# A change to a kernel

A Trainium2 kernel in raw Bass. Each change is traced through the code before it is run; then its result is given, and at the end why.

## The inputs

From the reference program:

~~~python
D_MODEL = 1024
BATCH = 1
SEQ = 256
DEPTH = 2
HEAD_DIM = 64
N_HEADS_A = 8
N_HEADS_B = 8
N_KV_B = 2
GQA_GROUP = N_HEADS_B // N_KV_B
DILATED_BRANCHES = ((128, 1), (512, 4), (2048, 16))
SWA_WINDOW = 128
BLK = 128
ROPE_THETA = 10000.0
D_FF = 3584
N_EXPERTS = 8
TOP_K = 2
RMS_EPS = 1e-5
WIDTH_A = N_HEADS_A * HEAD_DIM
WIDTH_B = N_HEADS_B * HEAD_DIM
KV_WIDTH_B = N_KV_B * HEAD_DIM
MIX_WIDTH = WIDTH_A + WIDTH_B
IN_SIZES = (WIDTH_A, WIDTH_A, WIDTH_A, WIDTH_B, KV_WIDTH_B, KV_WIDTH_B)
IN_WIDTH = sum(IN_SIZES)
IN_SPLITS = tuple(int(c) for c in np.cumsum(IN_SIZES)[:-1])
N_DENSE = (DEPTH + 1) // 2
N_MOE = DEPTH // 2
DEPTH_2 = 1
CTX_LEN = 256
GRID_W = 64
N_HEADS = 8
D_ATTN = N_HEADS * 2 * HEAD_DIM
D_HYENA = D_MODEL
SHORT_CONV = 3
FILTER_EMB = 33
FILTER_ORDER = 64
DECAY_TARGET = 1e-2
FAST_DECAY_PCT = 0.3
SLOW_DECAY_PCT = 1.5
D_FF_2 = 2816
Q_BLOCK = 128
N_MOD = 9
N_PROJ = 3 * D_HYENA + 3 * D_ATTN + 2 * D_MODEL
EPS = 1e-6
_drawn_inputs = setup_inputs
def setup_inputs(seed=0):
    out = dict(first_inputs(seed))
    for name, value in second_inputs(seed + 1).items():
        if name != "x":
            out[name + "_2"] = value
    return out
def setup_inputs(seed=0):
    import zlib
    import numpy as np
    out = dict(_drawn_inputs(seed))
    spreads = {}
    factors = {'mix_norm_a': 3.757,
     'mix_norm_b': 3.913,
     'sinks': 4.783,
     'ffn_norm': 3.191,
     'final_norm': 2.795,
     'b_ada_2': 3.733,
     'norm_g_2': 4.8,
     'hy_conv_b_2': 36.881,
     'filt_b1_2': 4.479,
     'filt_b2_2': 4.377,
     'filt_b3_2': 3.135,
     'filt_freq_2': 8.0,
     'lambda_k1_2': 24.632,
     'subln_g_2': 64.0,
     'lambda_q2_2': 3.835,
     'lambda_k2_2': 6.613}
    for name, (base, spread) in spreads.items():
        noise = np.random.default_rng([zlib.crc32(name.encode()), seed]).standard_normal(out[name].shape)
        drawn = base * np.exp(spread * noise) if base else spread * noise
        out[name] = jnp.asarray(drawn.astype(out[name].dtype))
    for name, factor in factors.items():
        out[name] = (out[name] * factor).astype(out[name].dtype)
    return out
~~~

## The kernel

This version passes the check below. Parts that the changes do not touch are left out, as marked.

~~~python
import math
from contextlib import ExitStack
import numpy as np
import concourse.bass as bass
from concourse import mybir
F32 = mybir.dt.float32
F32R = mybir.dt.float32r
I32 = mybir.dt.int32
U32 = mybir.dt.uint32
ALU = mybir.AluOpType
ACT = mybir.ActivationFunctionType
X = mybir.AxisListType.X
P = 128
SEQ = 256
D = 1024
# ... lines 16 to 21 left out
NE = 8
QKV = 2304
BW = 512
FB = 256
# ... lines 26 to 36 left out
def shape_constants():
# ... lines 38 to 59 left out
    first = {k: v for k, v in parts.items()}
# ... lines 61 to 80 left out
    wt = np.full(L, 2.0)
# ... lines 82 to 100 left out
    def pack(ps):
        at, cols, off = {}, [], 0
        for n, m in ps.items():
# ... lines 104 to 109 left out
def build(nc, t, out, AT1, N1, AT2, N2):
    ctx = ExitStack()
    with ctx:
        def sb(name, shape, dt=F32):
            return ctx.enter_context(nc.sbuf_tensor(name, shape, dt))
        def sem(name):
            return ctx.enter_context(nc.semaphore(name))
# ... lines 117 to 122 left out
        ringB = sb("ringB", [P, 2, FB // P, D])
# ... lines 124 to 161 left out
            n = int(np.prod(shape))
            assert off + n <= AR_N, (off, n)
            v = arena[:, off:off + n]
            if len(shape) == 1:
                return v
            if len(shape) == 2:
                return v.rearrange("p (a b) -> p a b", a=shape[0])
            return v.rearrange("p (a b c) -> p a b c", a=shape[0], b=shape[1])
        vec_row = arow[:, :, :].rearrange("p w n -> p (w n)")
        qkv = ar(0, TILES, QKV)
        qr = ar(4608, TILES, 14 * P)
        qkT = ar(8192, 14, SEQ)
        S = [ar(11776, 4, 384), ar(16896, 4, 384)]
        PT = ar(13312, 4, 384)
        O = ar(14848, TILES, D)
        xgT = ar(0, KC, P)
        ye = ar(1024, D)
        sel = ar(2048, TILES, P)
        selg = ar(2304, TILES, P)
        selgT = ar(2560, TILES, P)
        chosen = ar(2816, TILES, NE)
        KF = ar(0, 5, D)
        c2 = ar(5120, N2)
        H0 = 5120 + N2
        hs, hd, ha = ar(H0, TILES, D), ar(H0 + 2048, TILES, D), ar(H0 + 4096, TILES, D)
        flt = ar(H0 + 6144, 1024)
        decay = ar(H0 + 6144 + 1024, D)
        H0 -= D
        x0T, uT = ar(H0, KC, SEQ), ar(H0 + 2048, KC, SEQ)
        utok = ar(H0 + 4096, TILES, D)
        Y = ar(H0 + 6144, 4, D)
        assert H0 + 6144 + 4096 <= AR_N
        YH = ar(0, TILES, D)
        V2 = ar(2048, 4, D)
        qT2 = ar(6144 + 256, KC, SEQ)
        kT2 = ar(8192 + 256, KC, 2 * SEQ)
        kraw = ar(12288 + 256, 4, D)
        qraw = ar(16384 + 256, TILES, D)
        E2 = ar(12288 + 256, 2, 2, 512)
        PT2 = ar(12288 + 256 + 2048, 2, 512)
        O2 = qraw
        SGh, SGd = ringB[:, 0, :, :], ringB[:, 1, :, :]
        Kc, Vc = gateG[:, 0:2, :], cs
        YD = ar(2048, TILES, D)
        def kv_dst(tt, n, cols):
            return kraw[:, tt, n * BW:n * BW + cols] if n < 2 else V2[:, tt, (n - 2) * BW:(n - 2) * BW + cols]
        def qk_dst(q):
            c, who = q // 3, q % 3
            return qT2[:, c, :] if who == 0 else kT2[:, c, (who - 1) * SEQ:who * SEQ]
        ps = ctx.enter_context(nc.psum_tensor("ps", [P, 8, 512], F32))
        def k1(name):
            o, n = AT1[name]
            return c1[:, o:o + n]
        def k2(name):
            o, n = AT2[name]
            return c2[:, o:o + n]
        ident = k1("ident")
        ones = k1("ones")
        consts_in, vecs_in, x_in, ctx_in, rows_in = (sem(n) for n in ("consts_in", "vecs_in", "x_in", "ctx_in", "rows_in"))
# ... lines 221 to 226 stand in the diff
        row_copied, spread, spread_copied, gain_in, pool_step, mods_ready = (sem(n) for n in ("row_copied", "spread", "spread_copied", "gain_in", "pool_step", "mods_ready"))
        act_step, dve_step = sem("act_step"), sem("dve_step")
        ang_ready, table_ready = sem("ang_ready"), sem("table_ready")
        x_ready = sem("x_ready")
        nrm_std, nrm_xn, nt_tp, nt_act, nt_dve = (sem(n) for n in ("nrm_std", "nrm_xn", "nt_tp", "nt_act", "nt_dve"))
        pj_act, pj_dve = sem("pj_act"), sem("pj_dve")
        silu_done, h_ready, tp_done, hdT_ready, down_done, acc_free = (sem(n) for n in ("silu_done", "h_ready", "tp_done", "hdT_ready", "down_done", "acc_free"))
        A_high, A_split = sem("A_high"), sem("A_split")
        B_high, B_low = sem("B_high"), sem("B_low")
        hd_high = sem("hd_high")
        xs_high, xs_split, xr_high, xr_split, xg_high, xg_split = (sem(n) for n in ("xs_high", "xs_split", "xr_high", "xr_split", "xg_high", "xg_split"))
        gcol_ready = sem("gcol_ready")
        rope_ready, qt_tp, qt_act, qt_dve = (sem(n) for n in ("rope_ready", "qt_tp", "qt_act", "qt_dve"))
        sc_done, nm_ready, e_ready, p_ready = (sem(n) for n in ("sc_done", "nm_ready", "e_ready", "p_ready"))
        pt_done, pt_act, pt_dve, pv_done, o_done = (sem(n) for n in ("pt_done", "pt_act", "pt_dve", "pv_done", "o_done"))
        rt_done, rt_ready, rt_exp = sem("rt_done"), sem("rt_ready"), sem("rt_exp")
        slot_mm, most_ready, col_ready, sel_ready, selg_ready = (sem(n) for n in ("slot_mm", "most_ready", "col_ready", "sel_ready", "selg_ready"))
        gathered, xg_ready, selg_tp, selgT_ready, mixed_back, added = (sem(n) for n in ("gathered", "xg_ready", "selg_tp", "selgT_ready", "mixed_back", "added"))
        f_mm, f_arg, f_sin, f_dec, f_h = (sem(n) for n in ("f_mm", "f_arg", "f_sin", "f_dec", "f_h"))
        k_mm, k_copied, rn_mm = sem("k_mm"), sem("k_copied"), sem("rn_mm")
        z_used, ut_tp, ut_copied, u_mm, y_ready, i_mm, i_used = (sem(n) for n in ("z_used", "ut_tp", "ut_copied", "u_mm", "y_ready", "i_mm", "i_used"))
        lam_ready, sl_sq, sl_std = sem("lam_ready"), sem("sl_sq"), sem("sl_std")
        s2_mm, s2_max, s2_exp, s2_p, s2_tp, s2_pt, s2_pv, s2_o = (sem(n) for n in ("s2_mm", "s2_max", "s2_exp", "s2_p", "s2_tp", "s2_pt", "s2_pv", "s2_o"))
        gates_open = sem("gates_open")
        y_mixed = sem("y_mixed")
        out_done = sem("out_done")
        a, b, s, f, ja, jd, q, xc = 0, 0, 0, 0, 0, 0, 0, 0
        ph = {}
        A_LANDED, TILES_THROUGH, landed, through = [], [], [[0, 0], [0, 0]], 0
        SPLIT = {}
        def take(nb, loads, tiles):
            nonlocal a, through
            for _ in range(nb):
                landed[a % 2][0] += 16 * loads
                A_LANDED.append(landed[a % 2][0])
                through += tiles
                TILES_THROUGH.append(through)
                a += 1
        def proj(name, nb, tiles=2, by="both"):
            nonlocal ja, jd
            ph[name] = dict(a=a, nb=nb, ja=ja, jd=jd, td=through, tiles=tiles, by=by)
            take(nb, 1, tiles)
            ja += {"both": nb * tiles // 2, "act": nb * tiles, "dve": 0}[by]
# ... lines 270 to 276 stand in the diff
            xc += 1 if times == 1 else 0
            b += nb * times
            s += nb * TILES * times
            f += times
        def ada(l):
            ph[f"ada{l}"] = dict(a=a, td=through)
            take(NADA // 2, 1, 1)
        proj("in0", 5)
        ada(0)
        proj("out0", 2, by="dve")
        ffn("dense", NB1)
        proj("in1", 5)
        ada(1)
        proj("out1", 2, by="dve")
        ffn("moe", NB1, NE)
        ffn("ff0c", NB2)
        ffn("ff0x", NB2)
        proj("kvc", 4, by="act")
        ph["z"] = dict(a=a, nb=6, td=through)
        take(6, 1, 4)
        proj("hyo", 2)
        proj("q2", 2)
        proj("kv2", 4)
        proj("gt2", 4, by="act")
        proj("dao", 2, by="dve")
        proj("wo", 2)
        ffn("ff1", NB2)
        NORMS = ["attn0", "mix0", "ffn0", "attn1", "mix1", "ff0c", "ffn1", "ff0x", "mixc", "mixx", "ff1"]
        call = {n: i for i, n in enumerate(NORMS)}
        XR = {n: i + 1 for i, n in enumerate(["out0", "dense", "out1", "moe", "final", "ff0c", "ff0x", "mixer", "ff1"])}
        SQ = {n: i + 1 for i, n in enumerate(["attn0", "mix0", "ffn0", "attn1", "mix1", "ff0c", "ffn1", "final", "ff0x", "ff0c_out", "mixc",
                                              "ff0x_out", "mixx", "wo_out", "ff1", "ff1_out"])}
        COL_OF = {m: j for j, m in enumerate((0, 1, 3, 4, 6, 7))}
        GATE_OF = {2: ((0, 0), (1, 1)), 5: ((2, 0),), 8: ((3, 0),)}
        UNITS = [1 if n // 2 in COL_OF else len(GATE_OF[n // 2]) for n in range(NADA)]
        def units_before(n):
            return sum(UNITS[:n])
        VROWS = (120, 96, 72)
        def qk_bank(c):
            return (2, 3, 0, 1)[c % 4] if c < 8 else 2 + c % 2
        def pairs(eng, nb, first=0, straight=False):
            lo, hi = first // 2, nb // 2
            if straight:
                for n in range(2 * lo, 2 * hi):
                    yield n, n // 2, n % 2
            elif hi - lo > 1:
                with eng.Fori(lo, hi) as i:
                    for u in range(2):
                        yield i * 2 + u, i, u
            elif hi - lo == 1:
                for u in range(2):
                    yield 2 * lo + u, lo, u
            if nb % 2:
                yield nb - 1, nb // 2, 0
        def blocks(eng, nb, body, head=1):
            m = (nb - 1) // 2
            for i in range(head):
                body(i, 0, False)
                body(i, 1, False)
            with eng.Fori(head, m) as i:
# ... lines 337 to 342 left out
        def thru(p, T, e, i, u, tt, back=0):
            return ffn_count(p, T, e, i, u, tt, back) + (p["td"] - p["s"])
        def started(v):
            return not isinstance(v, int) or v > 0
# ... lines 347 to 357 left out
                ins.then_inc(self.sm, 1)
                self.n += 1
                self.eng.wait_ge(self.sm, self.n)
        block = ctx.enter_context(nc.Block())
        @block.sync
        def _(sp):
            w2d = lambda ap: ap.rearrange("(k p) n -> p k n", p=P)
            def half_free(a, h):
                if a - 2 in SPLIT:
                    sp.wait_ge(A_split, 2 * SPLIT[a - 2] + h + 1)
                elif h == 0:
                    sp.wait_ge(A_lo_free, a - 1)
                else:
                    sp.wait_ge(tile_done, TILES_THROUGH[a - 2])
            def load_A(a, n, w, width=BW, first=0):
                v = w2d(w)
                for h in range(2):
                    if a >= 2:
                        half_free(a, h)
                    sl = slice(4 * h, 4 * h + 4)
                    sp.dma_start(ringA[:, a % 2, sl, 0:width], v[:, sl, bass.ds(n * BW + first, width)]).then_inc(A_full[a % 2][h], 16)
            def load_proj(p, w, first=0):
                for n in range(p["nb"]):
                    load_A(p["a"] + n, n, w, first=first)
            def load_ffn(p, wg, wu, wd, e=0):
                nb = p["nb"]
                vd = wd.rearrange("(k p) n -> p k n", p=P)
                def A(n, i, u):
                    a0 = p["a"] + u
                    for h in range(2):
                        if isinstance(i, int) and i == 0 and a0 - 2 not in SPLIT:
                            half_free(a0, h)
                        else:
                            sp.wait_ge(A_split, e * (2 * nb) + i * 4 + (2 * (p["q"] + u) - 3 + h))
                        sl = slice(4 * h, 4 * h + 4)
                        sp.dma_start(ringA[:, a0 % 2, sl, 0:FB], w2d(wg)[:, sl, bass.ds(n * FB, FB)]).then_inc(A_full[a0 % 2][h], 16)
                        sp.dma_start(ringA[:, a0 % 2, sl, FB:BW], w2d(wu)[:, sl, bass.ds(n * FB, FB)]).then_inc(A_full[a0 % 2][h], 16)
                def B(n, i, u):
                    b0 = p["b"] + u
                    v = e * nb + i * 2 + (b0 - 1)
                    if started(v):
                        sp.wait_ge(B_low, v)
                    sp.dma_start(ringB[:, b0 % 2, :, :], vd[:, bass.ds(n * 2, 2), :]).then_inc(B_full[b0 % 2], 16)
                A(0, 0, 0)
                A(1, 0, 1)
                B(0, 0, 0)
                A(2, 1, 0)
                B(1, 0, 1)
                A(3, 1, 1)
                B(2, 1, 0)
                with sp.Fori(2, nb // 2) as i:
                    A(i * 2, i, 0)
                    B(i * 2 - 1, i - 1, 1)
                    A(i * 2 + 1, i, 1)
                    B(i * 2, i, 0)
                m = nb // 2
                if nb % 2:
                    A(nb - 1, m, 0)
                    B(nb - 2, m - 1, 1)
# ... lines 417 to 423 stand in the diff
                    g, up = wg(e), wu(e)
                    for h in range(2):
                        if isinstance(e, int) and isinstance(i, int) and i == 0:
                            half_free(a0, h)
                        else:
                            sp.wait_ge(A_split, e * (2 * nb) + i * 4 + (2 * (p["q"] + u) - 3 + h))
# ... lines 430 to 456 stand in the diff
            for n, r in rows:
                sp.dma_start(vst[at:at + r, 0, :], t[n].rearrange("(r q) -> r q", q=P)).then_inc(vecs_in, 16)
                at += r
            sp.dma_start(vst[0:72, 1, :], t["hy_conv_w_2"].rearrange("(r q) -> r q", q=P)).then_inc(vecs_in, 16)
            sp.dma_start(vst[72:96, 1, :], t["hy_conv_b_2"].rearrange("(r q) -> r q", q=P)).then_inc(vecs_in, 16)
            sp.dma_start(vst[0:72, 2, :], t["b_ada_2"].rearrange("(r q) -> r q", q=P)).then_inc(vecs_in, 16)
            sp.dma_start(c1[:, :], t["const1"]).then_inc(consts_in, 16)
            sp.dma_start(x[:, :, :], t["x"].rearrange("(t p) n -> p t n", p=P)).then_inc(x_in, 16)
            sp.dma_start(posi[:, :], t["positions"].rearrange("(t p) -> p t", p=P), allow_slow_non_contiguous=True).then_inc(x_in, 16)
            for l in range(2):
                wi = t["w_in"][l * D:(l + 1) * D, :]
                p = ph[f"in{l}"]
                for n in range(5):
                    load_A(p["a"] + n, n, wi, FB if n == 4 else BW)
                    if l == 0 and n == 1:
                        sp.dma_start(fnrow[:, :], t["final_norm"].partition_broadcast(P)).then_inc(rows_in, 16)
                        sp.dma_start(sinkr[:, :, :].rearrange("p a b -> p (a b)"), t["sinks"].partition_broadcast(P)).then_inc(rows_in, 16)
                        sp.dma_start(rout[:, :, :], w2d(t["router"])).then_inc(rows_in, 16)
                        sp.dma_start(cs[:, :, :], t["ctx_2"].rearrange("(t p) n -> p t n", p=P)).then_inc(ctx_in, 16)
                for n in range(NADA // 2):
                    load_A(ph[f"ada{l}"]["a"] + n, NADA // 2 * l + n, t["w_ada_2"])
                load_proj(ph[f"out{l}"], t["w_out"][l * D:(l + 1) * D, :])
# ... lines 479 to 485 stand in the diff
            kvc = lambda n: load_A(ph["kvc"]["a"] + n, n % 2, t["w_in_2"], first=(5 if n < 2 else 4) * D)
            kvc(0)
            kvc(1)
            sp.wait_ge(x_ready, XR["ff0x"])
            sp.dma_start(c2[:, :], t["const2"]).then_inc(c2_in, 16)
            sp.dma_start(flt[0:33, 0:64], t["filt_w1_2"]).then_inc(filt_in, 16)
            sp.dma_start(flt[0:64, 64:128], t["filt_w2_2"]).then_inc(filt_in, 16)
            sp.dma_start(flt[0:64, 128:192], t["filt_w3_2"]).then_inc(filt_in, 16)
            for n, nm in enumerate(("filt_b1_2", "filt_b2_2", "filt_b3_2", "filt_freq_2")):
                sp.dma_start(flt[0:64, 192 + n:193 + n], t[nm].rearrange("(p o) -> p o", o=1), allow_slow_non_contiguous=True).then_inc(filt_in, 16)
            kvc(2)
            sp.wait_ge(nt_tp, 8 * (call["mixx"] + 1))
            sp.dma_start(xn[0:64, :, :].rearrange("p a b -> p (a b)"), t["filt_w4_2"]).then_inc(w4_in, 16)
            kvc(3)
            load_proj(ph["z"], t["w_in_2"])
            load_proj(ph["hyo"], t["w_hy_out_2"])
            sp.wait_ge(i_used, KC)
            for n, nm in enumerate(("lambda_q1_2", "lambda_k1_2", "lambda_q2_2", "lambda_k2_2")):
                sp.dma_start(small[:, 64 * n:64 * n + 64], t[nm].partition_broadcast(P)).then_inc(rope2_in, 16)
            sp.dma_start(small[:, 256:384], t["subln_g_2"].partition_broadcast(P)).then_inc(rope2_in, 16)
            o = AT2["cos2"][0]
            sp.dma_start(arena[:, 6144:6400], t["const2"][:, o:o + 256]).then_inc(rope2_in, 16)
            load_proj(ph["q2"], t["w_in_2"], 3 * D)
            load_proj(ph["kv2"], t["w_in_2"], 4 * D)
            load_proj(ph["gt2"], t["w_in_2"], 6 * D)
            load_proj(ph["dao"], t["w_da_out_2"])
            load_proj(ph["wo"], t["w_o_2"])
            sp.wait_ge(y_mixed, 4)
            load_ffn(ph["ff1"], t["w_ff_in_2"][D:2 * D, 0:FF2], t["w_ff_in_2"][D:2 * D, FF2:2 * FF2], t["w_ff_out_2"][FF2:2 * FF2, :])
            sp.wait_ge(x_ready, XR["ff1"])
            sp.dma_start(out.rearrange("(t p) n -> p t n", p=P), x[:, :, :]).then_inc(out_done, 16)
            sp.wait_ge(out_done, 16)
        @block.tensor
        def _(pe):
            mm = nc.tensor.matmul
            tr = nc.tensor.transpose
            def norm(c):
                for k in range(KC):
                    if k == 0:
                        pe.wait_ge(nrm_xn, c + 1)
                    if k >= 2:
                        ev = nt_act if k % 2 == 0 else nt_dve
                        pe.wait_ge(ev, 4 * c + k // 2)
                    for tt in range(TILES):
                        last = tr(ps[:, 2 + k % 2, tt * P:(tt + 1) * P], xn[:, tt, k * P:(k + 1) * P], ident)
                    last.then_inc(nt_tp, 1)
            def norm_ready(c):
                pe.wait_ge(nt_act, 4 * (c + 1))
                pe.wait_ge(nt_dve, 4 * (c + 1))
            def project(p, lhs, bank=lambda u, tt: 4 + 2 * u + tt, last_cols=BW, between=None):
                nb, T = p["nb"], p["tiles"]
                if p["ja"]:
                    pe.wait_ge(pj_act, p["ja"])
                    pe.wait_ge(pj_dve, p["jd"])
                for n, i, u in pairs(pe, nb, straight=not p["ja"]):
                    a0 = p["a"] + u
                    cols = last_cols if nb % 2 and isinstance(n, int) and n == nb - 1 else BW
                    for tt in range(T):
                        if not (isinstance(n, int) and n < 2):
# ... lines 545 to 554 left out
            def feed(p, lhs, T, e=0, ready=None, xsm=None, after=None, head=1, leads=True, drains=True):
# ... lines 556 to 584 left out
                def down(i, u):
                    first = isinstance(i, int) and i == 0 and u == 0
                    for tt in range(T):
# ... lines 588 to 591 left out
                        if tt == 0:
                            pe.wait_ge(B_low, e * nb + i * 2 + (p["b"] + u + 1))
# ... lines 594 to 614 left out
            moe = ph["moe"]
# ... lines 616 to 625 left out
            def scatter(e, tt):
                if tt == 0:
                    pe.wait_ge(selgT_ready, e + 1)
                    pe.wait_ge(acc_free, e + (moe["f"] + 1))
# ... lines 630 to 636 left out
            def expert(e):
# ... lines 638 to 648 left out
                feed(moe, lambda l, tt, k: xgs[:, l, k, :], 1, e, 2 * e + 1, xg_split, after, head=2, leads=first, drains=final)
# ... lines 650 to 788 left out
            with pe.If(pe.value_load(most[0:1, 0:1], min_val=0, max_val=SEQ) < CAP + 1):
                gather(0)
                expert(0)
                with pe.Fori(1, NE - 1) as e:
# ... lines 793 to 796 left out
            with pe.Else():
                with pe.Fori(0, NE - 1) as e:
                    feed(moe, split_stream, 2, e, 1, xr_split)
                feed(moe, split_stream, 2, NE - 1, 1, xr_split)
            feed(ph["ff0c"], split_stream, 2, ready=2 * ph["ff0c"]["xc"] + 1, xsm=xs_split)
            norm(call["ff0x"])
            feed(ph["ff0x"], split_stream, 2, ready=2 * ph["ff0x"]["xc"] + 1, xsm=xs_split)
# ... lines 804 to 955 left out
                for q in range(4):
                    last = tr(ps[:, 2, q * P:(q + 1) * P], E2[:, n % 2, 0, q * P:(q + 1) * P], ident)
                last.then_inc(s2_tp, 1)
                gates_part(n)
                pe.wait_ge(s2_pt, n + 1)
                if n:
                    pe.wait_ge(s2_o, n)
                for q in range(4):
                    last = mm(ps[:, 0, 0:P], PT2[:, n % 2, q * P:(q + 1) * P], (V2 if q < 2 else Vc)[:, q % 2, h * P:(h + 1) * P], start=q == 0, stop=q == 3)
                last.then_inc(s2_pv, 1)
            for c in range(KC):
                if c == 0:
                    pe.wait_ge(sl_std, 2)
                q = 24 + c
                pe.wait_ge(qt_act if q % 2 == 0 else qt_dve, 14 + q // 2)
                for tt in range(TILES):
                    last = tr(ps[:, 2 + q % 2, tt * P:(tt + 1) * P], O2[:, tt, c * P:(c + 1) * P], ident)
                last.then_inc(qt_tp, 1)
            pe.wait_ge(qt_act, 30)
            pe.wait_ge(qt_dve, 30)
            project(ph["dao"], lambda tt, k: hcT[:, k, tt * P:(tt + 1) * P])
            for c in range(KC):
                if c % 4 == 0:
                    pe.wait_ge(y_mixed, c // 2 + 2)
                q = 32 + c
                pe.wait_ge(qt_act if q % 2 == 0 else qt_dve, 14 + q // 2)
                for tt in range(TILES):
                    last = tr(ps[:, 2 + q % 2, tt * P:(tt + 1) * P], YH[:, tt, c * P:(c + 1) * P], ident)
                last.then_inc(qt_tp, 1)
            pe.wait_ge(qt_act, 34)
            pe.wait_ge(qt_dve, 34)
            project(ph["wo"], lambda tt, k: hcT[:, k, tt * P:(tt + 1) * P])
            norm(call["ff1"])
            feed(ph["ff1"], split_stream, 2, ready=2 * ph["ff1"]["xc"] + 1, xsm=xs_split)
        @block.gpsimd
        def _(pool):
            G = nc.gpsimd
            ch = Chain(pool, pool_step)
            pool.wait_ge(vt_copied, 1)
            pool.wait_ge(spread_copied, units_before(NADA))
            for m, j in COL_OF.items():
                last = G.tensor_tensor(modT[:, j, :, :], modT[:, j, :, :], vcol[:, 2, 8 * m:8 * m + 8].unsqueeze(2).broadcast_to([P, KC, 2]), ALU.add)
            ch.done(last)
            for j in range(3):
                for who in range(2):
                    ch.done(G.tensor_scalar(adaS[:, j, who, :], modT[:, 2 * j + 1, :, who], 1.0, None, ALU.add))
                    last = G.tensor_tensor(adaS[:, j, who, :], adaS[:, j, who, :], vcol[:, 0, 48 + 16 * j:56 + 16 * j], ALU.mult)
                ch.done(last)
            pool.sem_inc(mods_ready, 1)
            for w, (gain, bias, rows_, fac) in enumerate(((1, 2, (0, 1), 0.5), (3, 5, (2,), 1.0), (5, 8, (3,), 0.5))):
                pool.dma_start(vec_row, t["b_ada_2"][bias * D:(bias + 1) * D].partition_broadcast(P)).then_inc(gain_in, 16)
                pool.wait_ge(gain_in, 32 * w + 16)
                for g in rows_:
                    ch.done(G.tensor_tensor(gateG[:, g, :], gateG[:, g, :], vec_row, ALU.add))
                pool.dma_start(vec_row, t["norm_g_2"][gain * D:(gain + 1) * D].partition_broadcast(P)).then_inc(gain_in, 16)
                for g in rows_:
                    ch.done(G.tensor_scalar(gateG[:, g, :], gateG[:, g, :], fac, None, ALU.mult))
                pool.wait_ge(gain_in, 32 * w + 32)
# ... lines 1014 to 1019 stand in the diff
            ch = Chain(act, act_step)
            def squares(src, nparts, eps, dst=None):
                n = D // nparts
                for tt in range(TILES):
                    for q in range(nparts):
                        j = tt * nparts + q
                        ch.done(A(xn[:, tt, q * n:(q + 1) * n] if dst is None else dst(tt, q), src(tt)[:, q * n:(q + 1) * n], ACT.Square, accum_out=ss[:, j:j + 1]))
                A(std[:, 0:2 * nparts], ss[:, 0:2 * nparts], ACT.Sqrt, bias=epsc[eps], scale=1.0 / n).then_inc(nrm_std, 1)
            epsc = {1e-5: small[:, 500:501], 1e-6: small[:, 501:502]}
            def norm(c, wait, src, scale, bias=None, dst=None, nparts=1, eps=1e-5, parts=False):
                for sm, v in wait:
                    act.wait_ge(sm, v)
                stats(c, [], src, nparts, eps)
                chunks(c, scale, bias, dst, parts)
            def stats(c, wait, src, nparts=1, eps=1e-5):
                for sm, v in wait:
                    act.wait_ge(sm, v)
                if c:
                    act.wait_ge(nt_tp, 8 * c)
                squares(src, nparts, eps)
            def chunks(c, scale, bias, dst, parts=False):
                for k in range(0, KC, 2):
                    act.wait_ge(nt_tp, 8 * c + k + 1)
                    kw = {} if bias is None else dict(bias=bias(k))
                    A(dst[:, k, :], ps[:, 2 + k % 2, 0:SEQ], ACT.Copy if bias is None else ACT.Identity, scale=scale(k), **kw).then_inc(nt_act, 1)
                    if parts and k % 4 == 2:
                        h = k // 4
                        act.wait_ge(nt_act, 4 * c + 2 * (h + 1))
                        act.wait_ge(nt_dve, 4 * c + 2 * (h + 1))
                        A(xs[:, 0, 4 * h:4 * h + 4, :], dst[:, 4 * h:4 * h + 4, :], ACT.Copy).then_inc(xs_high, 1)
            def copy_out(p, dst, func=ACT.Copy, last_cols=BW, bank=lambda u, tt: 4 + 2 * u + tt, straight=True):
                nb, T = p["nb"], p["tiles"]
                for n, i, u in pairs(act, nb, straight=straight):
                    cols = last_cols if nb % 2 and isinstance(n, int) and n == nb - 1 else BW
                    for tt in range(0, T, 2 if p["by"] == "both" else 1):
                        act.wait_ge(tile_done, i * (2 * T) + (u * T + tt + 1 + p["td"]))
                        A(dst(tt, n, cols), ps[:, bank(u, tt), 0:cols], func).then_inc(pj_act, 1)
            def A_parts(p, e, i, u, h):
                act.wait_ge(A_full[(p["a"] + u) % 2][h], e * (16 * p["nb"]) + i * 32 + A_LANDED[p["a"] + u])
                if h == 0:
                    act.wait_ge(A_lo_free, e * p["nb"] + i * 2 + (p["a"] + u))
                else:
                    act.wait_ge(tile_done, e * (2 * p["nb"]) + i * 4 + TILES_THROUGH[p["a"] + u - 1])
                A(As[:, h, 0, :, :], ringA[:, (p["a"] + u) % 2, 4 * h:4 * h + 4, :], ACT.Copy).then_inc(A_high, 1)
            def x_parts(src, c, high=xs_high):
                act.wait_ge(nt_act, 4 * (c + 1))
                act.wait_ge(nt_dve, 4 * (c + 1))
                for h in range(2):
                    A(xs[:, 0, 4 * h:4 * h + 4, :], src[:, 4 * h:4 * h + 4, :], ACT.Copy).then_inc(high, 1)
            def feed(p, T, e=0, ahead=False, head=1, leads=True, drains=True, before=None, split_rows=None):
                nb = p["nb"]
                def hidden(i, u):
                    for tt in range(T):
                        act.wait_ge(tp_done, ffn_count(p, T, e, i, u, tt))
                        v = ffn_count(p, T, e, i, u, tt, 1)
                        if started(v):
                            act.wait_ge(down_done, v)
                        A(hds[:, tt if T == 2 else u, 0, :, :].rearrange("p a b -> p (a b)"), ps[:, 2 + tt, 0:FB], ACT.Copy).then_inc(hd_high, 2 // T)
                def body(i, u, last):
                    if before and isinstance(i, int):
                        before(2 * i + u)
                    if not (leads and isinstance(i, int) and i == 0 and u == 0):
                        hidden(*((i, 0) if u else (i - 1, 1)))
                    nxt = (i + 1, 0) if u else (i, 1)
                    if not last or ahead:
                        A_parts(p, e, *nxt, 0)
                    if last and split_rows:
                        split_rows(0)
                    for tt in range(T):
                        act.wait_ge(tile_done, thru(p, T, e, i, u, tt))
                        v = ffn_count(p, T, e, i, u, tt, 3 - T)
                        if started(v):
                            act.wait_ge(h_ready, v)
                        A(sg[:, tt if T == 2 else u, :], ps[:, tt if T == 2 else u, 0:FB], ACT.Silu).then_inc(silu_done, 2 // T)
                    if not last or ahead:
                        A_parts(p, e, *nxt, 1)
# ... lines 1096 to 1102 stand in the diff
                    A(Bs[:, :, 0, :], ringB[:, b0 % 2, :, :], ACT.Copy).then_inc(B_high, 1)
                    if last and drains:
                        hidden(i, u)
                blocks(act, nb, body, head)
            def spread_row(n):
                m, half = n // 2, n % 2
                for q in range(UNITS[n]):
                    act.wait_ge(spread, units_before(n) + q + 1)
                    if m in COL_OF:
                        A(modT[:, COL_OF[m], 4 * half:4 * half + 4, :], ps[:, 1, 0:8].rearrange("p (k w) -> p k w", w=2), ACT.Copy).then_inc(spread_copied, 1)
                    else:
                        A(gateG[:, GATE_OF[m][q][0], half * BW:(half + 1) * BW], ps[:, 1, :], ACT.Copy).then_inc(spread_copied, 1)
            def modulation(l, j):
                n = NADA // 2 * l + j
                act.wait_ge(tile_done, ph[f"ada{l}"]["td"] + j + 1)
                if n >= 2:
                    act.wait_ge(spread, units_before(n - 1))
                A(arow[:, n % 2, :], ps[:, 1, :], ACT.Copy).then_inc(row_copied, 1)
            def rows_part(e, h):
                act.wait_ge(xg_ready, 2 * e + (h + 1))
                A(xgs[:, 0, 4 * h:4 * h + 4, :], xgT[:, 4 * h:4 * h + 4, :], ACT.Copy).then_inc(xg_high, 1)
            def keep_y(e):
                act.wait_ge(down_done, e * (2 * NB1) + (ph["moe"]["s"] + 2 * NB1))
                A(ye[:, :], ps[:, 4:6, :].rearrange("p a b -> p (a b)"), ACT.Copy).then_inc(acc_free, 1)
            def expert(e):
                first, final = isinstance(e, int) and e == 0, isinstance(e, int) and e == NE - 1
                def before(n):
                    if n == 1 and not first:
                        keep_y(e - 1)
                    if n == NB1 - 1:
                        act.wait_ge(selg_tp, e + 1)
                        A(selgT[:, :, :].rearrange("p a b -> p (a b)"), ps[:, 3, 0:TILES * P], ACT.Copy).then_inc(selgT_ready, 1)
                feed(ph["moe"], 1, e, True, 2, first, final, before, None if final else lambda h: rows_part(e + 1, h))
                if final:
                    keep_y(e)
            col = lambda r: (lambda k: vcol[:, 0, r + k:r + k + 1])
            act.wait_ge(vt_copied, 1)
            A(cT[:, :, 0:2].rearrange("p k w -> p w k"), vcol[:, 0, 96:112].rearrange("p (w k) -> p w k", w=2), ACT.Silu).then_inc(c_silu, 1)
            act.wait_ge(ang_ready, 1)
            a4 = small[:, 0:128].rearrange("p (t f) -> p t f", t=TILES)
            for tt in range(TILES):
                A(sinT[:, tt, 32:64], a4[:, tt, 0:32], ACT.Sin)
                A(sinT[:, tt, 0:32], a4[:, tt, 0:32], ACT.Sin, scale=-1.0)
                A(cosT[:, tt, 0:32], a4[:, tt, 32:64], ACT.Sin)
                A(cosT[:, tt, 32:64], a4[:, tt, 32:64], ACT.Sin).then_inc(table_ready, 1)
            def mod_cols(j, who):
                return lambda k: adaS[:, j, who, k:k + 1], lambda k: modT[:, 2 * j, k, who:who + 1]
            for l in range(2):
                norm(call[f"attn{l}"], [(x_in, 32)] if l == 0 else [(x_ready, XR["dense"])], lambda tt: x[:, tt, :], col(8 * l), dst=hT)
                copy_out(ph[f"in{l}"], lambda tt, n, cols: qkv[:, tt, n * BW:n * BW + cols], last_cols=FB)
                def heads_out(c):
                    act.wait_ge(qt_tp, 14 * l + c + 1)
                    A(qkT[:, c, :], ps[:, qk_bank(c), 0:SEQ], ACT.Copy).then_inc(qt_act, 1)
                def exponentials(g, js):
                    o = 64 * (g % 2)
                    if js[0] == 0:
                        act.wait_ge(nm_ready, 4 * l + g + 1)
                    for j in js:
                        for tt in range(TILES):
# ... lines 1162 to 1197 left out
                p = ph["dense"] if l == 0 else ph["moe"]
# ... lines 1199 to 1207 left out
            with act.If(act.value_load(most[0:1, 0:1], min_val=0, max_val=SEQ) < CAP + 1):
# ... lines 1209 to 1211 left out
                with act.Fori(1, NE - 1) as e:
                    expert(e)
                expert(NE - 1)
            with act.Else():
                x_parts(hT, call["ffn1"], xr_high)
                with act.Fori(0, NE - 1) as e:
                    feed(ph["moe"], 2, e, True)
                feed(ph["moe"], 2, NE - 1, True)
            act.wait_ge(x_ready, XR["moe"])
# ... lines 1221 to 1235 left out
            def context_out(q):
                n, tt = q // 2, q % 2
                act.wait_ge(tile_done, ph["kvc"]["td"] + q + 1)
# ... lines 1239 to 1285 left out
            for n in range(16):
# ... lines 1287 to 1292 left out
                if n % 2:
                    tile, p = n // 2, ph["gt2"]
                    act.wait_ge(tile_done, p["td"] + tile + 1)
# ... lines 1296 to 1319 left out
        def _(dve):
# ... lines 1321 to 1349 left out
            def copy_out(p, dst, last_cols=BW, bank=lambda u, tt: 4 + 2 * u + tt):
                nb, T = p["nb"], p["tiles"]
                for n, i, u in pairs(dve, nb, straight=True):
                    cols = last_cols if nb % 2 and n == nb - 1 else BW
                    for tt in range(1, T, 2):
                        dve.wait_ge(tile_done, n * T + tt + 1 + p["td"])
                        V.tensor_copy(dst(tt, n, cols), ps[:, bank(u, tt), 0:cols]).then_inc(pj_dve, 1)
            def add_out(p, between):
                for n in range(p["nb"]):
                    for tt in range(TILES):
                        dve.wait_ge(tile_done, 2 * n + tt + 1 + p["td"])
# ... lines 1361 to 1380 left out
            def feed(p, T, e=0, ahead=False, head=1, leads=True, drains=True, after=None, split_rows=None):
# ... lines 1382 to 1388 left out
                def body(i, u, last):
# ... lines 1390 to 1408 left out
                    V.tensor_tensor(Bs[:, :, 1, :], ringB[:, (p["b"] + u) % 2, :, :], f32(Bs[:, :, 0, :]), ALU.subtract).then_inc(B_low, 1)
# ... lines 1410 to 1418 left out
            def one_hot(e, n, gated):
                flat = lambda v: v[:, bass.ds(e, 1), :].rearrange("p o t -> p (o t)")
# ... lines 1421 to 1442 left out
            def expert(e):
# ... lines 1444 to 1456 left out
                feed(ph["moe"], 1, e, True, 2, first, final, after, None if final else lambda h: rows_part(e + 1, h))
# ... lines 1458 to 1487 left out
            def mod_cols(j, who):
                return dict(scale=lambda k: adaS[:, j, who, k:k + 1], bias=lambda k: modT[:, 2 * j, k, who:who + 1])
# ... lines 1490 to 1504 left out
            for l in range(2):
# ... lines 1506 to 1510 left out
                for n in range(5):
                    cols = FB if n == 4 else BW
                    dve.wait_ge(tile_done, p["td"] + 2 * n + 2)
# ... lines 1514 to 1581 left out
                p = ph["dense"] if l == 0 else ph["moe"]
# ... lines 1583 to 1592 left out
            A_parts(ph["moe"], 0, 0, 0, 1)
# ... lines 1594 to 1623 left out
            p = ph["moe"]
            gcol = small[:, 340:342]
            with dve.If(dve.value_load(most[0:1, 0:1], min_val=0, max_val=SEQ) < CAP + 1):
# ... lines 1627 to 1631 left out
                with dve.Fori(1, NE - 1) as e:
# ... lines 1633 to 1637 left out
            with dve.Else():
                def all_tokens(e):
                    feed(p, 2, e, True)
                    dve.wait_ge(acc_free, e + 1)
                    V.tensor_copy(gcol, gates[:, bass.ds(e, 1), :].rearrange("p o t -> p (o t)")).then_inc(gcol_ready, 1)
# ... lines 1643 to 1647 left out
                with dve.Fori(0, NE - 1) as e:
# ... lines 1649 to 1652 left out
            x_parts(hcT, ph["ff0c"]["xc"])
# ... lines 1654 to 1661 left out
            chunks(call["ff0x"], dst=hT, parts=ph["ff0x"]["xc"], **mod_cols(0, 0))
# ... lines 1663 to 1697 left out
            for c in range(24):
                bk = ps[:, 4 + c % 4, :]
                dst = x0T[:, c, :] if c < 8 else uT[:, c - 8, :] if c < 16 else xn[:, 0, 0:SEQ]
                dve.wait_ge(tile_done, ph["z"]["td"] + c + 1)
# ... lines 1702 to 1795 left out
            for n in range(2):
                for tt in range(TILES):
                    c = slice(n * BW, (n + 1) * BW)
                    dve.wait_ge(tile_done, p["td"] + 2 * n + tt + 1)
# ... lines 1800 to 1808 left out
            norm(call["ff1"], "ff1", x, dst=hT, parts=ph["ff1"]["xc"], **mod_cols(2, 0))
# ... lines 1810 to 1812 left out
LAYOUT = {
    "x": (SEQ, D), "positions": (SEQ,), "attn_norm": (-1,), "w_in": (2 * D, QKV), "mix_norm_a": (-1,), "mix_norm_b": (-1,),
    "sinks": (-1,), "w_out": (2 * D, D), "ffn_norm": (-1,), "dense_w_gate": (D, FF), "dense_w_up": (D, FF), "dense_w_down": (FF, D),
    "router": (D, NE), "moe_w_gate": (NE, D, FF), "moe_w_up": (NE, D, FF), "moe_w_down": (NE, FF, D), "final_norm": (D,),
# ... lines 1817 to 1822 left out
def kernel(**inputs):
# ... lines 1824 to 1827 left out
    arrays = {n: np.ascontiguousarray(inputs[n]).reshape(s) for n, s in LAYOUT.items()}
    arrays["const1"], arrays["const2"] = const1, const2
    t = {n: nc.dram_tensor(f"in_{n}", a.shape, mybir.dt.from_np(a.dtype), kind="ExternalInput").ap() for n, a in arrays.items()}
    out = nc.dram_tensor("out", (SEQ, D), F32, kind="ExternalOutput").ap()
    build(nc, t, out, at1, const1.shape[1], at2, const2.shape[1])
    r = run(nc, [{f"in_{n}": a for n, a in arrays.items()}], core_ids=[0])
    return r.results[0]["out"].reshape(1, SEQ, D)
~~~

## The check

Each version is built for the chip and then run in the instruction-level simulator with its race detector on. The run must end, and the outputs must be finite and agree with the reference within bounds. A version can fail by a data race, a semaphore race, a deadlock, NaN or inf, wrong values, a read of memory that it has not written, or a refusal by the build. The simulator fills memory that was never written with NaN and refuses most reads of bytes that still belong to an earlier tile.

## Change 1, to the kernel above

~~~diff
--- before.py
+++ after.py
@@ -221,6 +221,7 @@
         c2_in, w4_in, filt_in, rope2_in = (sem(n) for n in ("c2_in", "w4_in", "filt_in", "rope2_in"))
         A_full = [[sem(f"A_full{s}{h}") for h in range(2)] for s in range(2)]
         B_full = [sem(f"B_full{s}") for s in range(2)]
+        B_soft = [sem(f"B_soft{s}") for s in range(2)]
         A_lo_free = sem("A_lo_free")
         tile_done = sem("tile_done")
         vt_done, vt_copied, c_silu = sem("vt_done"), sem("vt_copied"), sem("c_silu")
@@ -270,7 +271,7 @@
             jd += {"both": nb * tiles // 2, "dve": nb * tiles, "act": 0}[by]
         def ffn(name, nb, times=1):
             nonlocal b, s, f, q, xc
-            ph[name] = dict(a=a, b=b, s=s, f=f, nb=nb, td=through, q=q, xc=xc)
+            ph[name] = dict(a=a, b=b, s=s, f=f, full=B_soft if name == "moe" else B_full, fb=sum(v["nb"] for n_, v in ph.items() if "full" in v and n_ != "moe") if name != "moe" else 0, nb=nb, td=through, q=q, xc=xc)
             SPLIT.update((a + n, q + n) for n in range(nb * times))
             take(nb * times, 2, TILES)
             q += nb * times
@@ -417,7 +418,7 @@
                     B(nb - 1, m, 0)
                 else:
                     B(nb - 1, m - 1, 1)
-            def load_experts(p, wg, wu, wd):
+            def load_experts(p, wg, wu):
                 nb = p["nb"]
                 def A(e, i, u):
                     n, a0 = i * 2 + u, p["a"] + u
@@ -430,27 +431,16 @@
                         sl = slice(4 * h, 4 * h + 4)
                         sp.dma_start(ringA[:, a0 % 2, sl, 0:FB], w2d(g)[:, sl, bass.ds(n * FB, FB)]).then_inc(A_full[a0 % 2][h], 16)
                         sp.dma_start(ringA[:, a0 % 2, sl, FB:BW], w2d(up)[:, sl, bass.ds(n * FB, FB)]).then_inc(A_full[a0 % 2][h], 16)
-                def B(e, i, u):
-                    n, b0 = i * 2 + u, p["b"] + u
-                    v = e * nb + i * 2 + (b0 - 1)
-                    if started(v):
-                        sp.wait_ge(B_low, v)
-                    sp.dma_start(ringB[:, b0 % 2, :, :], wd(e).rearrange("(k p) n -> p k n", p=P)[:, bass.ds(n * 2, 2), :]).then_inc(B_full[b0 % 2], 16)
                 def rest(e):
                     A(e, 0, 1)
-                    B(e, 0, 0)
                     with sp.Fori(1, nb // 2) as i:
                         A(e, i, 0)
-                        B(e, i - 1, 1)
                         A(e, i, 1)
-                        B(e, i, 0)
                 A(0, 0, 0)
                 rest(0)
                 with sp.Fori(1, NE) as e:
                     A(e, 0, 0)
-                    B(e - 1, nb // 2 - 1, 1)
                     rest(e)
-                B(NE - 1, nb // 2 - 1, 1)
             rows = [("attn_norm", 16), ("ffn_norm", 16), ("mix_norm_a", 8), ("mix_norm_b", 8), ("norm_g_2", 48),
                     ("c_2", 8), ("c_ctx_2", 8), ("hy_bias_2", 8)]
             at = 0
@@ -479,7 +469,7 @@
                 if l == 0:
                     load_ffn(ph["dense"], t["dense_w_gate"], t["dense_w_up"], t["dense_w_down"])
             one = lambda w: lambda e: w[bass.ds(e, 1), :, :].rearrange("o k n -> (o k) n")
-            load_experts(ph["moe"], one(t["moe_w_gate"]), one(t["moe_w_up"]), one(t["moe_w_down"]))
+            load_experts(ph["moe"], one(t["moe_w_gate"]), one(t["moe_w_up"]))
             g0 = t["w_ff_in_2"][0:D, 0:FF2], t["w_ff_in_2"][0:D, FF2:2 * FF2], t["w_ff_out_2"][0:FF2, :]
             load_ffn(ph["ff0c"], *g0)
             load_ffn(ph["ff0x"], *g0)
@@ -1014,6 +1004,21 @@
                 for g in rows_:
                     ch.done(G.tensor_tensor(gateG[:, g, :], gateG[:, g, :], vec_row, ALU.mult))
                 pool.sem_inc(mods_ready, 1)
+            def load_down(e):
+                p, nb = ph["moe"], ph["moe"]["nb"]
+                wd = t["moe_w_down"][bass.ds(e, 1), :, :].rearrange("o k n -> (o k) n").rearrange("(k p) n -> p k n", p=P)
+                def B(i, u):
+                    n, b0 = i * 2 + u, p["b"] + u
+                    pool.wait_ge(B_low, e * nb + i * 2 + (b0 - 1))
+                    pool.dma_start(ringB[:, b0 % 2, :, :], wd[:, bass.ds(n * 2, 2), :]).then_inc(B_soft[b0 % 2], 16)
+                B(0, 0)
+                B(0, 1)
+                with pool.Fori(1, nb // 2) as i:
+                    B(i, 0)
+                    B(i, 1)
+            load_down(0)
+            with pool.Fori(1, NE) as e:
+                load_down(e)
         @block.scalar
         def _(act):
             A = nc.scalar.activation
@@ -1096,7 +1101,7 @@
                     if last and split_rows:
                         split_rows(1)
                     b0 = p["b"] + u
-                    act.wait_ge(B_full[b0 % 2], e * (8 * nb) + i * 16 + 16 * (b0 // 2 + 1))
+                    act.wait_ge(p["full"][b0 % 2], e * (8 * nb) + i * 16 + 16 * ((p["fb"] + u) // 2 + 1))
                     v = ffn_count(p, 2, e, i, u, 1, 1)
                     if started(v):
                         act.wait_ge(down_done, v)
~~~

### Trace

1. Hunks in order.
 - Semaphores: adds `B_soft[0..1]`.
 - `ffn` bookkeeping: adds `full` (which semaphore pair) and `fb` (blocks loaded earlier on `B_full`).
 - `load_experts`: drops `wd`, the inner `B`, and each call to it. `A` loads stay on the sync queue.
 - Call site: drops the fourth argument.
 - gpsimd: adds `load_down`, 14 loads per expert into `ringB`, waiting on `B_low` and raising `B_soft`.
 - scalar `feed`: the wait before reading `ringB` becomes `p["full"][b0 % 2]` with `(p["fb"] + u) // 2`.

2. Constants. FB is 256, D_FF is 3584 and D_FF_2 is 2816, so the block counts are 14 (NB1) and 11 (NB2). Running `ffn` in order: dense has b = 0; moe has b = 14 and takes 14 * 8 = 112 blocks; ff0c has b = 126, ff0x 137, ff1 148. The generator for `fb` tests `"full" in v` before it reads `v["nb"]`, so the `ada` entries without `nb` raise nothing. The new entry is not yet in `ph` while its own sum is formed. Thus `fb` is 0 for dense, 0 for moe, 14 for ff0c, 25 for ff0x and 36 for ff1.

3. Do the `B_full` targets match the increments now that moe no longer adds to it?
 - Dense puts 7 loads in each slot, 112 per semaphore.
 - ff0c, u = 0: slot 126 % 2 = 0, target 16 * (14 // 2 + 1) = 128, which is 112 + 16. u = 1: slot 1, target 16 * (15 // 2 + 1) = 128, also its eighth load.
 - ff0c's 11 blocks put 6 in slot 0 and 5 in slot 1, giving 13 and 12.
 - ff0x, u = 0: slot 137 % 2 = 1, target 16 * (25 // 2 + 1) = 208 = 13 loads, the next one. u = 1: slot 0, target 224 = 14 loads, also next. Its 11 blocks leave 18 in each slot.
 - ff1, u = 0: slot 0, target 16 * (36 // 2 + 1) = 304 = 19 loads; u = 1: slot 1, also 304.
 Each match holds because moe's 112 is even, so `fb` and `b` have equal parity. The term `i * 16` adds one load per slot per pair.

4. Do the `B_soft` targets match? For moe, `b0` = 14 + u and the slot is u. The target is e * 112 + i * 16 + 16. Expert 0, i = 0: 16. Expert 0, i = 6: 112. Expert 1, i = 0: 128. Expert 7, i = 6: 784 + 112 = 896 = 56 loads. `load_down` issues `B(0, 0)`, `B(0, 1)` and then i = 1..6, which is 7 loads per slot per expert, with experts 0 and then 1..7. The totals agree.

5. Can a gpsimd load overwrite a slot still being read? The line is `pool.wait_ge(B_low, e * nb + i * 2 + (b0 - 1))`.
 - e = 0, i = 0, u = 0: 13, meaning dense block 12, the last in slot 0, has been split. u = 1: 14, meaning block 13 in slot 1.
 - e = 0, i = 3, u = 0: 19, block 18.
 - e = 1, i = 0, u = 0: 27, block 26, feeding block 28.
 - e = 7, i = 6, u = 1: 98 + 12 + 14 = 124, block 123 before block 125.
 `B_low` is raised by the vector instruction that reads `ringB` and also reads the high part `Bs[:, :, 0, :]` that scalar derived from `ringB`. It therefore follows both readers of the slot. The same formula stood in the removed `B`.

6. Does moving queues let the first moe loads start too early? Before, they sat behind out1's ring frees on the sync queue. Now they sit behind `spread_copied` for all units and the gain work, so they may land as early as layer 1's output projection. The question is whether anything else uses `ringB` there. The printed aliases are `SGh, SGd`, whose names and neighbours belong to the later mixer with `gt2`; that follows moe. The attention buffers `qkv`, `qr`, `qkT`, `S`, `PT` and `O` are in the arena. Lines 124 to 161 are left out, and no printed line places another user in `ringB` in that span. Nothing printed supports a collision.

7. Handover from moe back to sync. ff0c's first `B` waits v = 125, then 126. Block 124 (slot 0) and block 125 (slot 1) are the last gpsimd writes. Each lands before `B_soft`, scalar waits for that, vector follows, and `B_low` reaches 125 and 126. The writes from two queues to one slot are thus ordered through a semaphore chain, as the Trainium skill's DMA page requires, since queue order alone orders nothing across two queues.

8. Are two DMAs in flight on one `B_soft`? The DMA page warns that a shared semaphore can be filled by a later DMA's early increments. Slot u's next load waits for the split of its previous contents, and that split needed the full 16 first. Hence at most one load per `B_soft` semaphore is in flight.

9. Could there be a cycle? Gpsimd reaches `load_down` after `vt_copied`, `spread_copied` and its own `gain_in`, all produced by layer 1's `ada1` or earlier, and none waits for moe. It raises `mods_ready` three times before that. Sync now runs only `A` for moe, gated by `A_split`; dropping its `B_low` waits removes blocking. `B_low` for blocks 0..13 of moe needs `B_soft`, whose loads need only earlier `B_low` counts. The routing branch does not matter: gpsimd has no branch, and both arms run 14 blocks for each of eight experts.

10. Legality. The load is plain float32 HBM to SBUF, 128 partitions, 8 KiB each, with no cast. Gpsimd may issue that, and it does not touch PSUM. The destination `[P, 2, D]` matches the `[p, 2, 1024]` source. At 4 KiB runs this is about 256 runs per load, spread over 16 engines. The source expression with `bass.ds(e, 1)` is the earlier one. Vector's port lock can delay descriptor writes, which costs time only.

11. Does another engine still count moe on `B_full`? The printed vector line reads `Bs` high, so it must already follow scalar's `B_high`; lines 1390 to 1408 that hold its waits are left out. The printed waits on `B_full` come only from the scalar line that was changed.

12. Forecast: every count agrees in the first, middle and last trips. The riskiest new access is gpsimd's early write of `ringB` slot 0 for expert 0, closed by `B_low` reaching 13. What remains is an unseen user of `ringB` or `B_full`. The version is expected to pass.

Verdict before the run: it passes the check (chance of passing: 84 in 100).

### Result

The version passed the check. It also gave the right result on a Trainium2 chip.

## Why change 1 passed

A near version failed with a data race:

~~~text
RaceCondition: Single-core race (core 0)
READ(ringB) without proper synchronization with prior op WRITE(ringB) that updates B_full0 to 224, but this READ only waited on B_full0 >= 208. The prior op is SDMA packets on HWDGE queue of SP (qSPDynamicHW) engines 0,1,2,3,4,5,6,7,8,9,10,11,12,13,14,15 (#668 on engine 0).
Prior Instruction I-606 :  SP DMACopy wait:S[B_low]>=137 out=[dt.float32@ringB_set:[[4096, 128], [1024, 2], [1, 1024]]] in=[dt.float32@in_w_ff_out_2_set+262144:[[1024, 128], [131072, 2], [1, 1024]]] queue=qSPDynamicHW mode=Copy oob_is_err=True cce_op=AluOpType.bypass single_packet=False ant_dge_precooked=True  update:S[B_full0]+=16
[cut]
~~~

From that version to this one:

~~~diff
--- before.py
+++ after.py
@@ -1102,5 +1102,5 @@
                         split_rows(1)
                     b0 = p["b"] + u
-                    act.wait_ge(p["full"][b0 % 2], e * (8 * nb) + i * 16 + 16 * (p["fb"] // 2 + 1))
+                    act.wait_ge(p["full"][b0 % 2], e * (8 * nb) + i * 16 + 16 * ((p["fb"] + u) // 2 + 1))
                     v = ffn_count(p, 2, e, i, u, 1, 1)
                     if started(v):
~~~

The easiest place to break is the scalar engine's wait before it reads `ringB`. The `moe` loads now raise `B_soft`, issued by `pool.dma_start`, so `B_full` skips 112 blocks. Its target can no longer come from `b0`; it comes from `p["fb"]`, the blocks loaded on `B_full` so far (14 for ff0c, 25 for ff0x, 36 for ff1). The line that keeps it right is `16 * ((p["fb"] + u) // 2 + 1)`.

The near version dropped `+ u`. With an even `fb` nothing changes: 14 // 2 and 15 // 2 are both 7. With ff0x's 25, u = 1 asks for 16 * (25 // 2 + 1) = 208, not 16 * (26 // 2 + 1) = 224. Slot 0 already stands at 208 after dense's 7 loads and ff0c's 6, so the wait passes before the new load lands.

The message fits: I-606 waits `B_low` >= 137, the value for block 138 (slot 0, second block of ff0x), its source offset 262144 is block n = 1, and it raises `B_full0` to 224 while the read waited for 208. The rule, from the code and the message, is that for a ring slot with at most one load per semaphore in flight, a consumer's target must equal the count after its own load. `B_soft` needs 16 more per pair, and `B_low` protects each slot from being overwritten.

The trace in hindsight. Step 3 decided it: ff0x's 208 for slot 1 and 224 for slot 0; the second is exactly where the near version failed.

Step 9 has three false phrases. "It raises `mods_ready` three times before that": it is four, one `pool.sem_inc(mods_ready, 1)` before the loop over `w` and three in it. "Sync now runs only `A` for moe, gated by `A_split`": expert 0's first two blocks go through `half_free`, and since out1's blocks are not in `SPLIT`, wait on `A_lo_free` and `tile_done`. "All produced by layer 1's `ada1` or earlier" does not hold for `gain_in`: gpsimd's own `vec_row` loads raise it, after the `spread_copied` wait. None of the three changes the outcome.

Steps 6 and 11 rested on left-out lines. The pass shows no conflict in the simulator from another `ringB` user or `B_full` wait; the chip run gave the right result.

To carry over. When some loads of a two-slot ring move to another semaphore, recount each remaining wait per slot from the loads still raising it, and test u = 0 and u = 1 for a phase whose starting count is odd.
